# A change to a kernel

A Trainium2 kernel in raw Bass. Each change is traced through the code before it is run; then its result is given, and at the end why.

## The inputs

From the reference program:

~~~python
D_MODEL = 1024
BATCH = 1
SEQ = 256
DEPTH = 1
CHUNK = 64
NORM_EPS = 1e-5
SB_HEADS = 8
SB_HEAD_DIM = 64
SB_WIDTH = SB_HEADS * SB_HEAD_DIM
Q_BLOCK = 128
POOL_WINDOWS = (2, 4, 8, 16)
POOL_GROUPS = len(POOL_WINDOWS)
POOL_GROUP_DIM = 128
POOL_WIDTH = POOL_GROUPS * POOL_GROUP_DIM
MIX_WIDTH = SB_WIDTH + POOL_WIDTH
IN_PROJ_WIDTH = 3 * SB_WIDTH + POOL_WIDTH
N_EXPERTS = 32
TOP_K = 4
D_FF = D_MODEL
SWIGLU_LIMIT = 7.0
SWIGLU_ALPHA = 1.702
EXPERT_BLOCK = 256
kernel_name = "stickbreak_pool_hybrid_moe"
_drawn_inputs = setup_inputs
def setup_inputs(seed: int = 0) -> dict:
    key = jax.random.key(seed)
    ks = jax.random.split(key, 17)
    f32 = jnp.float32
    nrm = lambda k, shape, s: jax.random.normal(k, shape, f32) * s
    L = DEPTH
    return {
        "x": jax.random.normal(ks[0], (BATCH, SEQ, D_MODEL), f32),
        "norm1_g": 1.0 + nrm(ks[1], (L, D_MODEL), 0.02),
        "w_in": nrm(ks[2], (L, D_MODEL, IN_PROJ_WIDTH), D_MODEL ** -0.5),
        "sb_norm_g": 1.0 + nrm(ks[3], (L, SB_WIDTH), 0.02),
        "w_pool": nrm(ks[4], (L, POOL_GROUPS, POOL_GROUP_DIM, POOL_GROUP_DIM), POOL_GROUP_DIM ** -0.5),
        "pool_scale": 1.0 + nrm(ks[5], (L, POOL_GROUPS, POOL_GROUP_DIM), 0.02),
        "w_out": nrm(ks[6], (L, MIX_WIDTH, D_MODEL), MIX_WIDTH ** -0.5),
        "norm2_g": 1.0 + nrm(ks[7], (L, D_MODEL), 0.02),
        "w_router": nrm(ks[8], (L, D_MODEL, N_EXPERTS), D_MODEL ** -0.5),
        "b_router": nrm(ks[9], (L, N_EXPERTS), 0.01),
        "w_gate_up": nrm(ks[10], (L, N_EXPERTS, D_MODEL, 2 * D_FF), D_MODEL ** -0.5),
        "b_gate_up": nrm(ks[11], (L, N_EXPERTS, 2 * D_FF), 0.02),
        "w_down": nrm(ks[12], (L, N_EXPERTS, D_FF, D_MODEL), D_FF ** -0.5),
        "b_down": nrm(ks[13], (L, N_EXPERTS, D_MODEL), 0.02),
        "final_norm_g": 1.0 + nrm(ks[14], (D_MODEL,), 0.02),
    }
def setup_inputs(seed=0):
    import zlib
    import numpy as np
    out = dict(_drawn_inputs(seed))
    spreads = {}
    factors = {'b_router': 2.869, 'b_gate_up': 6.653, 'b_down': 7.547, 'final_norm_g': 2.869}
    for name, (base, spread) in spreads.items():
        noise = np.random.default_rng([zlib.crc32(name.encode()), seed]).standard_normal(out[name].shape)
        drawn = base * np.exp(spread * noise) if base else spread * noise
        out[name] = __import__('jax').numpy.asarray(drawn.astype(out[name].dtype))
    for name, factor in factors.items():
        out[name] = (out[name] * factor).astype(out[name].dtype)
    return out
~~~

## The kernel

This version passes the check below. Parts that the changes do not touch are left out, as marked.

~~~python
from contextlib import ExitStack
import concourse.bass as bass
from concourse import mybir
F32 = mybir.dt.float32
I32 = mybir.dt.int32
BF16 = mybir.dt.bfloat16
ALU = mybir.AluOpType
ACT = mybir.ActivationFunctionType
AX_X = mybir.AxisListType.X
P = 128
EPS = 1e-5
TOP_K = 4
WINDOWS = (2, 4, 8, 16)
LIMIT = 7.0
ALPHA = 1.702
SLOTS = 64
SENTINEL = 2.0e38
TAKEN = 3.0e38
def build(nc, x, norm1_g, w_in, sb_norm_g, w_pool, pool_scale, w_out, norm2_g, w_router, b_router,
          w_gate_up, b_gate_up, w_down, b_down, final_norm_g, out):
    _, S, D = x.shape
    NIN = w_in.shape[2]
    _, NE, _, F2 = w_gate_up.shape
    F = F2 // 2
    SBW = sb_norm_g.shape[1]
    _, NG, GC, _ = w_pool.shape
    HD = 64
    TT = S // P
    KD = D // P
    KF = F // P
    NPAIR = SBW // P
    HALF = 512
    assert (S, D, F, NIN, NE, SBW, NG, GC) == (256, 1024, 1024, 2048, 32, 512, 4, 128)
    CHUNK = 2048
    RING = 16
    UP_CHUNKS = KD
    DOWN_CHUNKS = KF // 2
    PER_EXPERT = UP_CHUNKS + DOWN_CHUNKS
    BODY = 4
    NBODY = NE // BODY
    PER_BODY = BODY * PER_EXPERT
    GEN = PER_BODY // RING
    FIRST_SLOT = RING - 4
    assert PER_BODY % RING == 0 and UP_CHUNKS == 8 and DOWN_CHUNKS == 4
    def slot_of(n):
        return (FIRST_SLOT + n) % RING
# ... lines 47 to 51 left out
    with ExitStack() as ctx:
        def sb(name, shape, dt=F32):
            return ctx.enter_context(nc.sbuf_tensor(name, shape, dt))
        def sem(name):
            return ctx.enter_context(nc.semaphore(name))
# ... lines 57 to 61 left out
        WO_ROWS = (4, 6, 0, 2)
        xres = sb("xres", [P, TT, D])
        xn = sb("xn", [P, TT, D])
        area = sb("area", [P, 10240])
        def part(lo, n, a=None):
            v = area[:, lo:lo + n]
            return v if a is None else v.rearrange("p (a b) -> p a b", a=a)
        hT = part(0, KD * S, KD)
# ... lines 70 to 73 left out
        lw = [part(6208 + 768 * i, 768, 2) for i in range(2)]
# ... lines 75 to 89 left out
        bias = sb("bias", [4, 2, HALF])
# ... lines 91 to 99 left out
        before = sb("before", [P, P])
# ... lines 101 to 116 left out
        stat = sb("stat", [P, 16])
        epsc = sb("epsc", [P, 1])
        most = sb("most", [1, 2])
        flag = sb("flag", [1, 1], I32)
        bank = [ctx.enter_context(nc.psum_tensor(f"bank{i}", [P, HALF], F32)) for i in range(8)]
        G1, G2, SBG, PSC = vecT[:, 0:8], vecT[:, 8:16], vecT[:, 16:20], vecT[:, 20:24]
        BG, BU, BY, BM = bank[4], bank[5], bank[6], bank[7]
        x_in = [sem(f"x_in{i}") for i in range(TT)]
# ... lines 125 to 132 left out
        bias_in = [sem(f"bias_in{i}") for i in range(2)]
        chunks_used = sem("chunks_used")
        bias_used = sem("bias_used")
        out_done = sem("out_done")
        consts, ones_c, pool_c, iota_f, edge_c = map(sem, ("consts", "ones_c", "pool_c", "iota_f", "edge_c"))
        vec_t, vec_c = sem("vec_t"), sem("vec_c")
        ssq1 = sem("ssq1")
        warm = sem("warm")
        ssq, rtd, rinv, xn_ok = map(sem, ("ssq", "rtd", "rinv", "xn_ok"))
        tr, tr_c, tr_a, wrouter_c = map(sem, ("tr", "tr_c", "tr_a", "wrouter_c"))
        qk_ok, v_ok, u_ok, wo_half = map(sem, ("qk_ok", "v_ok", "u_ok", "wo_half"))
        q_c, k_c, v_c, v2_c, u_c = map(sem, ("q_c", "k_c", "v_c", "v2_c", "u_c"))
        win_add, win_out, mix_ok = map(sem, ("win_add", "win_out", "mix_ok"))
        z_ok, t1, t2, t3, l_add, l_ok, zc_ok, a_exp, a_ok, o_ok, o_c, sq_ok, ms_ok = map(
            sem, ("z_ok", "t1", "t2", "t3", "l_add", "l_ok", "zc_ok", "a_exp", "a_ok", "o_ok", "o_c",
                  "sq_ok", "ms_ok"))
        hs_rt, hs_inv, sbn = map(sem, ("hs_rt", "hs_inv", "sbn"))
# ... lines 150 to 164 left out
                  "n_acc"))
        last_ok, sum_ok, fsq, fadd, frt, finv, fin = map(
            sem, ("last_ok", "sum_ok", "fsq", "fadd", "frt", "finv", "fin"))
        def up_w(n, gu, half):
            lo = slot_of(n) * CHUNK + gu * F + half * HALF
            return ring[:, lo:lo + HALF]
        def down_w(n, s, half):
            lo = slot_of(n) * CHUNK + s * D + half * HALF
            return ring[:, lo:lo + HALF]
        block = ctx.enter_context(nc.Block())
        @block.sync
        def _(sp):
            for tt in range(TT):
                sp.dma_start(xres[:, tt, :], x[0, tt * P:(tt + 1) * P, :]).then_inc(x_in[tt], 16)
            for k in range(KD):
                sp.dma_start(w_qk[:, k, :], w_in[0, k * P:(k + 1) * P, 0:2 * SBW]).then_inc(
# ... lines 181 to 191 left out
            def load_expert(e, m0, first):
                r = m0 // PER_EXPERT
                if not first or r >= 2:
                    sp.wait_ge(bias_used, e - 1)
                sp.dma_start(bias[:, r % 2, :], rows["bgu"][bass.ds(e * 4, 4), :]).then_inc(
                    bias_in[r % 2], 16)
                if first and r == 2:
# ... lines 199 to 238 left out
        def _(pool):
# ... lines 240 to 272 left out
            for gr in range(NG):
                pool.wait_ge(u_c, gr // 2 + 1)
                src = uT[:, gr, :]
                for lev in range(gr + 1):
# ... lines 277 to 282 left out
                    g.tensor_tensor(dst[:, 16:16 + S], src[:, 16:16 + S], src[:, 16 - w:16 - w + S],
                                    ALU.add).then_inc(win_add, 1)
                    n += 1
                    src = dst
        @block.scalar
        def _(act):
            a = nc.scalar
            for i, (src, lo, n) in enumerate(((norm1_g, 0, 8), (norm2_g, 8, 8), (sb_norm_g, 16, 4),
                                              (pool_scale, 20, 4))):
                v = src[0, :, :] if len(src.shape) == 3 else src.rearrange("l (r c) -> (l r) c", c=P)
                act.dma_start(vecs[lo:lo + n, :], v).then_inc(vecs_in[i], 16)
            act.wait_ge(edge_c, 3)
            a.activation(stat[:, 15:16], epsc[:], ACT.Sqrt).then_inc(warm, 1)
            act.wait_ge(x_in[0], 16)
            a.activation(xn[:, 0, :], xres[:, 0, :], ACT.Square,
                         accum_out=stat[:, 0:1]).then_inc(ssq, 1)
            act.wait_ge(ssq, 1)
            a.activation(stat[:, 2:3], stat[:, 0:1], ACT.Sqrt, scale=1.0 / D,
                         bias=epsc[:]).then_inc(rtd, 1)
            act.wait_ge(ssq1, 1)
            a.activation(stat[:, 3:4], stat[:, 1:2], ACT.Sqrt, scale=1.0 / D,
                         bias=epsc[:]).then_inc(rtd, 1)
            act.dma_start(wpool[:], w_pool[0].rearrange("g c d -> c g d")).then_inc(wpool_in, 16)
            act.dma_start(wrouter[:], w_router[0].rearrange("(k p) e -> p k e", p=P)).then_inc(
                wrouter_in, 16)
            act.dma_start(brow[:], b_router.broadcast_to([P, NE])).then_inc(brow_in, 16)
            act.dma_start(wide[0:NE, :], b_down[0]).then_inc(bdown_in, 16)
            act.wait_ge(qk_ok, 1)
            for b in range(2):
                a.activation(qkT[:, 2 * b:2 * b + 2, :],
                             bank[b][:].rearrange("p (a t) -> p a t", a=2), ACT.Copy,
                             scale=float(HD) ** -0.5).then_inc(q_c, 1)
            def softplus_tail(j):
                t = lw[j % 2]
                act.wait_ge(z_ok, j + 1)
                if j >= 2:
                    act.wait_ge(zc_ok, j - 1)
                for h in range(2):
                    a.activation(t[:, h, :], bank[2 * (j % 2) + h][:, 0:384], ACT.Abs).then_inc(t1, 1)
                act.wait_ge(t1, 2 * j + 2)
                a.activation(t[:], t[:], ACT.Exp, scale=-1.0).then_inc(t2, 1)
                act.wait_ge(t2, j + 1)
                a.activation(t[:], t[:], ACT.Ln, bias=1.0).then_inc(t3, 1)
            def weights_exp(j):
                act.wait_ge(zc_ok, j + 1)
                if j >= 2:
                    act.wait_ge(o_ok, j - 1)
                for h in range(2):
                    a.activation(aw[j % 2][:, h, :], bank[2 * (j % 2) + h][:, 0:384],
                                 ACT.Exp).then_inc(a_exp, 1)
            def square_out(j):
                act.wait_ge(o_c, j + 1)
                if j >= 1:
                    act.wait_ge(ms_ok, j)
                a.activation(sq[:], mixT[j], ACT.Square).then_inc(sq_ok, 1)
            def pooled_out(b):
                act.wait_ge(pool_ok, b + 1)
                for g in (2 * b, 2 * b + 1):
                    a.activation(mixT[4 + g], bank[6 + b][:, (g % 2) * S:(g % 2 + 1) * S],
                                 ACT.Copy, scale=PSC[:, g:g + 1]).then_inc(poolT_ok, 1)
            softplus_tail(0)
            softplus_tail(1)
            act.wait_ge(v_ok, 1)
            a.activation(vtok[:, 0, :], bank[4][:], ACT.Copy).then_inc(v_c, 1)
            weights_exp(0)
            weights_exp(1)
            square_out(0)
            softplus_tail(2)
            square_out(1)
            softplus_tail(3)
            pooled_out(0)
            weights_exp(2)
            weights_exp(3)
            square_out(2)
            pooled_out(1)
            square_out(3)
            act.wait_ge(ms_ok, NPAIR)
            for b in range(2):
                a.activation(lw[b][:].rearrange("p a b -> p (a b)")[:, 0:HALF], bank[4 + b][:],
                             ACT.Sqrt, bias=epsc[:]).then_inc(hs_rt, 1)
            for tt in range(TT):
                act.wait_ge(x2_ok, 2 * tt + 2)
                a.activation(xn[:, tt, :], xres[:, tt, :], ACT.Square,
                             accum_out=stat[:, 4 + tt:5 + tt]).then_inc(ssq, 1)
                act.wait_ge(ssq, tt + 2)
                a.activation(stat[:, 6 + tt:7 + tt], stat[:, 4 + tt:5 + tt], ACT.Sqrt,
                             scale=1.0 / D, bias=epsc[:]).then_inc(rtd, 1)
            act.wait_ge(tr, 8)
            a.activation(h2T[:, 4:8, P:2 * P], bank[7][:].rearrange("p (k t) -> p k t", k=4),
                         ACT.Copy).then_inc(tr_a, 1)
            for tt in range(TT):
                act.wait_ge(ntop, tt + 1)
                a.activation(ex[:, tt, :], lg[:, tt, 0:NE], ACT.Exp,
                             bias=negtop[:, tt:tt + 1]).then_inc(ex_ok, 1)
            act.wait_ge(flag_ok, 1)
            crowded = act.value_load(flag[0:1, 0:1], min_val=0, max_val=1)
            def fast_expert(e, r):
                act.wait_ge(gc_ok, e + 1)
                a.activation(sig, gatec, ACT.Sigmoid, scale=ALPHA).then_inc(sig_ok, 1)
                act.wait_ge(hT_ok, e + 1)
                a.activation(hidT, BG[:].rearrange("p (j t) -> p j t", j=4), ACT.Copy).then_inc(hT_c, 1)
                act.wait_ge(chunks_used, (e + 1) * PER_EXPERT)
                lo = (r % 2) * SLOTS
                a.activation(ypair[lo:lo + SLOTS, 0:HALF], BY[0:SLOTS, :], ACT.Copy).then_inc(y_lo, 1)
            with act.If(crowded):
                with act.Fori(0, NE) as e:
                    for tt in range(TT):
                        for hf in range(2):
                            n = e * 4 + (2 * tt + hf + 1)
                            act.wait_ge(n_gc, n)
                            a.activation(sig, gatec, ACT.Sigmoid, scale=ALPHA).then_inc(n_sig, 1)
                            act.wait_ge(n_hT, n)
                            a.activation(hidT_all[:, 4 * hf:4 * hf + 4, :],
# ... lines 396 to 401 left out
            for tt in range(TT):
                for hf in range(2):
                    n = 2 * tt + hf
                    act.wait_ge(sum_ok, n + 1)
                    a.activation(xn[:, tt, hf * HALF:(hf + 1) * HALF],
                                 xres[:, tt, hf * HALF:(hf + 1) * HALF], ACT.Square,
                                 accum_out=stat[:, n:n + 1]).then_inc(fsq, 1)
                act.wait_ge(fadd, tt + 1)
                a.activation(stat[:, 10 + tt:11 + tt], stat[:, 8 + tt:9 + tt], ACT.Sqrt,
                             scale=1.0 / D, bias=epsc[:]).then_inc(frt, 1)
        @block.vector
        def _(dve):
# ... lines 414 to 420 left out
            v.memset(negones[:], -1.0).then_inc(edge_c, 1)
            v.memset(epsc[:], EPS).then_inc(edge_c, 1)
            v.memset(rank[:], -1.0).then_inc(edge_c, 1)
            v.memset(lg[:, :, NE:NE + 4], SENTINEL).then_inc(edge_c, 1)
# ... lines 425 to 428 left out
            dve.wait_ge(edge_c, 9)
            v.reciprocal(edge[:], edge[:]).then_inc(edge_c, 1)
            dve.wait_ge(edge_c, 10)
            for g in range(NG):
                v.tensor_scalar(edge[:, g, :], edge[:, g, :], float(WINDOWS[g]), None,
                                ALU.mult).then_inc(edge_c, 1)
            v.memset(gtab[:, :, :, 0:2], 0.0).then_inc(edge_c, 1)
            dve.wait_ge(x_in[1], 16)
            v.tensor_tensor_reduce(out=xn[:, 1, :], in0=xres[:, 1, :], in1=xres[:, 1, :], scale=1.0,
                                   scalar=0.0, op0=ALU.mult, op1=ALU.add,
                                   accum_out=stat[:, 1:2]).then_inc(ssq1, 1)
            def normalise(tt, nth, col):
                dve.wait_ge(rtd, nth)
                v.reciprocal(stat[:, col:col + 1], stat[:, col:col + 1]).then_inc(rinv, 1)
                dve.wait_ge(rinv, nth)
                v.tensor_scalar(xn[:, tt, :], xres[:, tt, :], stat[:, col:col + 1], None,
                                ALU.mult).then_inc(xn_ok, 1)
            def gained(nth, tt, kh, dst, gains):
                dve.wait_ge(tr, nth)
                v.tensor_tensor(
                    dst[:, 4 * kh:4 * kh + 4, tt * P:(tt + 1) * P],
                    bank[4 + 2 * tt + kh][:].rearrange("p (k t) -> p k t", k=4),
                    gains[:, 4 * kh:4 * kh + 4].unsqueeze(2).to_broadcast([P, 4, P]),
                    ALU.mult).then_inc(tr_c, 1)
            for tt in range(TT):
                normalise(tt, tt + 1, 2 + tt)
            dve.wait_ge(vec_t, 1)
            v.tensor_copy(vecT[:], bank[0][:, 0:24]).then_inc(vec_c, 1)
            dve.wait_ge(vec_c, 1)
            for tt in range(TT):
                for kh in range(2):
                    gained(2 * tt + kh + 1, tt, kh, hT, G1)
            dve.wait_ge(qk_ok, 1)
            for b in range(2):
                v.tensor_copy(qkT[:, 4 + 2 * b:6 + 2 * b, :],
                              bank[2 + b][:].rearrange("p (a t) -> p a t", a=2)).then_inc(k_c, 1)
            def frames_out(b):
                dve.wait_ge(u_ok, b + 1)
                v.tensor_copy(uT[:, 2 * b:2 * b + 2, 16:16 + S],
                              bank[6 + b][:].rearrange("p (a t) -> p a t", a=2)).then_inc(u_c, 1)
            def softplus_head(j):
                t = lw[j % 2]
                dve.wait_ge(t3, j + 1)
                for h in range(2):
                    v.scalar_tensor_tensor(out=t[:, h, :], in0=bank[2 * (j % 2) + h][:, 0:384],
                                           scalar=0.0, in1=t[:, h, :], op0=ALU.max,
                                           op1=ALU.add).then_inc(l_add, 1)
                dve.wait_ge(l_add, 2 * j + 2)
                for c in (0, 256):
                    v.tensor_tensor(t[:, :, c:c + P], t[:, :, c:c + P],
                                    before[:].unsqueeze(1).to_broadcast([P, 2, P]),
                                    ALU.mult).then_inc(l_ok, 1)
            def weights_mask(j):
                t = aw[j % 2]
                dve.wait_ge(a_exp, 2 * j + 2)
                for c in (0, 256):
                    for h in range(2):
                        v.scalar_tensor_tensor(out=t[:, h, c:c + P], in0=t[:, h, c:c + P], scalar=1.0,
                                               in1=before[:], op0=ALU.min,
                                               op1=ALU.mult).then_inc(a_ok, 1)
            def heads_out(j):
                dve.wait_ge(o_ok, j + 1)
                v.tensor_copy(mixT[j], bank[4 + j % 2][:, 0:S]).then_inc(o_c, 1)
            def pool_mix(g):
                w = win[g % 2]
                dve.wait_ge(win_add, (g + 1) * (g + 2) // 2)
                v.tensor_tensor(w[:, 16:32], w[:, 16:32], edge[:, g, :], ALU.mult).then_inc(win_out, 1)
                dve.wait_ge(win_out, g + 1)
                v.scalar_tensor_tensor(out=uT[:, g, 16:16 + S], in0=w[:, 16:16 + S],
                                       scalar=1.0 / WINDOWS[g], in1=uT[:, g, 16:16 + S],
                                       op0=ALU.mult, op1=ALU.subtract).then_inc(mix_ok, 1)
            dve.wait_ge(wrouter_in, 16)
            v.tensor_tensor(wrouter[:], wrouter[:], G2.unsqueeze(2).to_broadcast([P, KD, NE]),
                            ALU.mult).then_inc(wrouter_c, 1)
            dve.wait_ge(consts, 8)
            v.tensor_copy(before_b[:], before[:]).then_inc(wrouter_c, 1)
            dve.wait_ge(edge_c, 15)
            softplus_head(0)
            softplus_head(1)
            dve.wait_ge(v_ok, 1)
            v.tensor_copy(vtok[:, 1, :], bank[5][:]).then_inc(v2_c, 1)
            weights_mask(0)
# ... lines 511 to 519 left out
            weights_mask(2)
            weights_mask(3)
            pool_mix(2)
            heads_out(2)
            pool_mix(3)
            heads_out(3)
            for b in range(2):
                r = lw[b][:].rearrange("p a b -> p (a b)")[:, 0:HALF]
                dve.wait_ge(hs_rt, b + 1)
                v.reciprocal(r, r).then_inc(hs_inv, 1)
            for j in range(NPAIR):
                b, lo = j % 2, (0 if j >= 2 else S)
                r = lw[b][:].rearrange("p a b -> p (a b)")[:, lo:lo + S]
                dve.wait_ge(hs_inv, b + 1)
                v.scalar_tensor_tensor(out=mixT[j], in0=mixT[j], scalar=SBG[:, j:j + 1],
                                       in1=r, op0=ALU.mult, op1=ALU.mult).then_inc(sbn, 1)
            def residual(tt, hf):
                dve.wait_ge(wo_ok, 1 if tt == 0 else 2 + hf)
                v.tensor_tensor(xres[:, tt, hf * HALF:(hf + 1) * HALF],
                                xres[:, tt, hf * HALF:(hf + 1) * HALF], bank[2 * tt + hf][:],
                                ALU.add).then_inc(x2_ok, 1)
            def moved(nth, tt, kh):
                dve.wait_ge(tr, nth)
                v.tensor_copy(h2T[:, 4 * kh:4 * kh + 4, tt * P:(tt + 1) * P],
                              bank[4 + 2 * tt + kh][:].rearrange("p (k t) -> p k t", k=4)
                              ).then_inc(tr_c, 1)
            residual(0, 0)
            residual(0, 1)
# ... lines 548 to 555 left out
            for tt in range(TT):
                dve.wait_ge(lg_ok, tt + 1)
                v.scalar_tensor_tensor(out=lg[:, tt, 0:NE], in0=bank[tt][:, 0:NE],
                                       scalar=stat[:, 6 + tt:7 + tt], in1=brow[:], op0=ALU.mult,
                                       op1=ALU.add).then_inc(lg_c, 1)
                dve.wait_ge(lg_c, tt + 1)
                v.max(out=top8[:, tt, :], in_=lg[:, tt, 0:NE]).then_inc(mx, 1)
# ... lines 563 to 572 left out
            def pick_rows(q, p):
                for tt in range(TT):
                    for r in range(2):
                        d = v.tensor_scalar(pick[p][:, tt, r * SLOTS:(r + 1) * SLOTS],
                                            iota[:, 1:SLOTS + 1], rank[:, tt, bass.ds(2 * q + r, 1)], None,
                                            ALU.is_equal)
                d.then_inc(pick_ok, 1)
            def scatter_matrix(q, p):
                dve.wait_ge(info_ok, q + 1)
                v.tensor_copy(info[:], BM[:, 0:3]).then_inc(info_c, 1)
                dve.wait_ge(info_c, q + 1)
                for r in range(2):
                    lo = r * SLOTS
                    d = v.tensor_scalar(scat[p][lo:lo + SLOTS, :], iota[lo:lo + SLOTS, :],
                                        info[lo:lo + SLOTS, 2:3], info[lo:lo + SLOTS, r:r + 1],
                                        ALU.is_equal, ALU.mult)
                d.then_inc(scat_ok, 1)
            def gathered(q, p, kh, ready, done, src=BM):
                dve.wait_ge(ready, q + 1)
                v.tensor_tensor(xT[p][:, 4 * kh:4 * kh + 4, :],
                                src[:].rearrange("p (k t) -> p k t", k=4),
                                G2[:, 4 * kh:4 * kh + 4].unsqueeze(2).to_broadcast([P, 4, P]),
                                ALU.mult).then_inc(done, 1)
# ... lines 596 to 627 left out
            def swiglu(n, ready, gbank, ubank, gc, uc, sg, tm, hh):
                dve.wait_ge(ready[0], ready[1])
                v.tensor_scalar(gatec, gbank[:], LIMIT, None, ALU.min).then_inc(gc, 1)
                v.tensor_scalar(upc, ubank[:], LIMIT, -LIMIT, ALU.min, ALU.max).then_inc(uc, 1)
                dve.wait_ge(gc, n)
                dve.wait_ge(uc, n)
                v.scalar_tensor_tensor(out=act_t, in0=upc, scalar=1.0, in1=gatec, op0=ALU.add,
                                       op1=ALU.mult).then_inc(tm, 1)
                dve.wait_ge(tm, n)
                dve.wait_ge(sg, n)
                v.tensor_tensor(act_h, act_t, sig, ALU.mult).then_inc(hh, 1)
            def rows_out(e, r):
                dve.wait_ge(chunks_used, (e + 1) * PER_EXPERT)
                lo = (r % 2) * SLOTS
                v.tensor_copy(ypair[lo:lo + SLOTS, HALF:D], BY[SLOTS:P, :]).then_inc(y_hi, 1)
            def fast_pair(q, p):
                pick_rows(q + 1, 1 - p)
                swiglu(2 * q + 1, (chunks_used, q * (2 * PER_EXPERT) + UP_CHUNKS), BG, BU, gc_ok, uc_ok, sig_ok, t_ok, h_ok)
                scatter_matrix(q + 1, 1 - p)
                rows_out(2 * q, 0)
                swiglu(2 * q + 2, (chunks_used, q * (2 * PER_EXPERT) + (PER_EXPERT + UP_CHUNKS)), BG, BU, gc_ok, uc_ok, sig_ok, t_ok, h_ok)
                gathered(q + 1, 1 - p, 0, ga_ok, xa_ok)
                gathered(q + 1, 1 - p, 1, gb_ok, xb_ok)
                rows_out(2 * q + 1, 1)
# ... lines 652 to 683 left out
            with dve.Else():
# ... lines 685 to 689 left out
                for tt in range(TT):
                    for hf in range(2):
                        dve.wait_ge(last_ok, 2 * tt + hf + 1)
                        v.tensor_tensor(xres[:, tt, hf * HALF:(hf + 1) * HALF],
                                        xres[:, tt, hf * HALF:(hf + 1) * HALF],
                                        bank[2 * tt + hf][:], ALU.add).then_inc(sum_ok, 1)
            dve.wait_ge(fg_in, 16)
            for tt in range(TT):
                dve.wait_ge(fsq, 2 * tt + 2)
                v.tensor_tensor(stat[:, 8 + tt:9 + tt], stat[:, 2 * tt:2 * tt + 1],
                                stat[:, 2 * tt + 1:2 * tt + 2], ALU.add).then_inc(fadd, 1)
            for tt in range(TT):
                dve.wait_ge(frt, tt + 1)
                v.reciprocal(stat[:, 10 + tt:11 + tt], stat[:, 10 + tt:11 + tt]).then_inc(finv, 1)
                dve.wait_ge(finv, tt + 1)
                for hf in range(2):
                    v.scalar_tensor_tensor(out=xn[:, tt, hf * HALF:(hf + 1) * HALF],
                                           in0=xres[:, tt, hf * HALF:(hf + 1) * HALF],
                                           scalar=stat[:, 10 + tt:11 + tt],
                                           in1=wide[:, hf * HALF:(hf + 1) * HALF], op0=ALU.mult,
                                           op1=ALU.mult).then_inc(fin, 1)
        @block.tensor
        def _(pe):
            t = nc.tensor
            def mm(o, l, r, start=False, stop=False):
                return t.matmul(o, l, r, start=start, stop=stop, skip_group_check=True)
            def keep_warm(n):
                for _ in range(n):
                    mm(bank[3][:], ones[:], ones[:].unsqueeze(1).to_broadcast([P, 4, P]), start=True)
            pe.wait_ge(ones_c, 1)
            keep_warm(26)
            for i in range(4):
                pe.wait_ge(vecs_in[i], 16)
            pe.wait_ge(consts, 8)
            t.transpose(bank[0][:, 0:24], vecs[:], ident[0:24, 0:24]).then_inc(vec_t, 1)
            def turn(src, tt, halves=(0, 1)):
                for kh in halves:
                    for k in range(4):
                        lo = (4 * kh + k) * P
                        m = t.transpose(bank[4 + 2 * tt + kh][:, k * P:(k + 1) * P],
                                        src[:, tt, lo:lo + P], ident[:])
                    m.then_inc(tr, 1)
            for tt in range(TT):
                pe.wait_ge(xn_ok, tt + 1)
                turn(xn, tt)
            pe.wait_ge(tr_c, 3)
            for k in range(KD):
                if k == 4:
                    pe.wait_ge(tr_c, 4)
                pe.wait_ge(wqk_in[k], 16)
                for c in range(8):
                    m = mm(bank[c // 2][:, (c % 2) * S:(c % 2 + 1) * S],
                           w_qk[:, k, c * P:(c + 1) * P], hT[:, k, :],
                           start=(k == 0 and c % 2 == 0), stop=(k == KD - 1 and c % 2 == 1))
            m.then_inc(qk_ok, 1)
            def project_v():
                for k in range(KD):
                    if k % 4 == 0:
                        pe.wait_ge(wv_in[k // 4], 16)
                    for tt in range(TT):
                        m = mm(bank[4 + tt][:], hT[:, k, tt * P:(tt + 1) * P], w_v[:, k, :],
                               start=(k == 0), stop=(k == KD - 1))
                m.then_inc(v_ok, 1)
            def project_u(b):
                for k in range(KD):
                    if b == 0 and k % 4 == 0:
                        pe.wait_ge(wu_in[k // 4], 16)
                    for c in (2 * b, 2 * b + 1):
                        m = mm(bank[6 + b][:, (c % 2) * S:(c % 2 + 1) * S],
                               w_u[:, k, c * P:(c + 1) * P], hT[:, k, :],
                               start=(k == 0 and c % 2 == 0), stop=(k == KD - 1 and c % 2 == 1))
                m.then_inc(u_ok, 1)
            pe.wait_ge(q_c, 2)
            pe.wait_ge(k_c, 2)
            def scores(j):
                if j >= 2:
                    pe.wait_ge(a_exp, 2 * j - 2)
                for h in range(2):
                    zb = bank[2 * (j % 2) + h]
                    q = qkT[h * HD:(h + 1) * HD, j, :]
                    kk = qkT[h * HD:(h + 1) * HD, NPAIR + j, :]
                    mm(zb[:, 0:S], kk[:, 0:P], q, start=True)
                    m = mm(zb[:, S:S + P], kk[:, P:S], q[:, P:S])
                m.then_inc(z_ok, 1)
            def after_sums(j):
                pe.wait_ge(l_ok, 2 * j + 2)
                for h in range(2):
                    zb = bank[2 * (j % 2) + h]
                    lt = lw[j % 2][:, h, :]
                    mm(zb[:, 0:S], negtri[:], lt[:, 0:S])
                    mm(zb[:, P:S], negones[:], lt[:, S:S + P])
                    m = mm(zb[:, S:S + P], negtri[:], lt[:, S:S + P], stop=True)
                m.then_inc(zc_ok, 1)
            def values(j):
                pe.wait_ge(a_ok, 4 * j + 4)
                if j >= 2:
                    pe.wait_ge(o_c, j - 1)
                for h in range(2):
                    hd = (2 * j + h) * HD
                    ob = bank[4 + j % 2][h * HD:(h + 1) * HD, :]
                    wt = aw[j % 2][:, h, :]
                    mm(ob[:, 0:S], vtok[:, 0, hd:hd + HD], wt[:, 0:S], start=True)
                    m = mm(ob[:, P:S], vtok[:, 1, hd:hd + HD], wt[:, S:S + P], stop=True)
                m.then_inc(o_ok, 1)
            def mean_squares(j):
                pe.wait_ge(sq_ok, j + 1)
                lo = 0 if j >= 2 else S
                mm(bank[4 + j % 2][:, lo:lo + S], headmean[:], sq[:], start=True,
                   stop=True).then_inc(ms_ok, 1)
            def map_pooled(b):
                if b == 0:
                    pe.wait_ge(wpool_in, 16)
                for g in (2 * b, 2 * b + 1):
                    pe.wait_ge(mix_ok, g + 1)
                    m = mm(bank[6 + b][:, (g % 2) * S:(g % 2 + 1) * S], wpool[:, g, :],
                           uT[:, g, 16:16 + S], start=(g % 2 == 0), stop=(g % 2 == 1))
                m.then_inc(pool_ok, 1)
            def output(tt, n, halves=(0, 1)):
# ... lines 808 to 812 left out
                else:
                    pe.wait_ge(sbn, k + 1)
                for hf in halves:
                    m = mm(bank[2 * tt + hf][:], mixT[k][:, tt * P:(tt + 1) * P],
                           w_o[:, n, hf * HALF:(hf + 1) * HALF], start=(n == 0),
                           stop=(n == KD - 1))
                return m
            pe.wait_ge(edge_c, 15)
            scores(0)
            scores(1)
            project_v()
            after_sums(0)
            after_sums(1)
            project_u(0)
            pe.wait_ge(v_c, 1)
            pe.wait_ge(v2_c, 1)
            values(0)
# ... lines 830 to 852 left out
            m.then_inc(wo_ok, 1)
            output(1, 4)
            output(1, 5)
            def logits(tt):
                for k in range(KD):
                    if tt == 0 and k % 4 == 0:
                        pe.wait_ge(tr_c, 5 + k // 4)
                    elif k == 0:
                        pe.wait_ge(tr_c, 7)
                    elif k == 4:
                        pe.wait_ge(tr_a, 1)
                    m = mm(bank[tt][:, 0:4 * NE], h2T[:, k, tt * P:(tt + 1) * P],
                           wrouter[:, k, :].unsqueeze(1).to_broadcast([P, 4, NE]),
                           start=(k == 0), stop=(k == KD - 1))
                m.then_inc(lg_ok, 1)
            pe.wait_ge(x2_ok, 1)
            turn(xres, 0, (0,))
# ... lines 870 to 890 left out
            def slot_info(q, p):
                for tt in range(TT):
                    m = mm(BM[:, 0:3], pick[p][:, tt, :], gtab[:, tt, bass.ds(q, 1), :].rearrange(
                        "p a b -> p (a b)"), start=(tt == 0), stop=(tt == 1))
                m.then_inc(info_ok, 1)
            def gather(q, p, kh, free, done, dst=BM):
                if free is not None:
                    pe.wait_ge(free, q + 1)
                for k in range(4):
                    f = (4 * kh + k) * P
                    for tt in range(TT):
                        m = mm(dst[:, k * P:(k + 1) * P], xn[:, tt, f:f + P], pick[p][:, tt, :],
                               start=(k == 0 and tt == 0), stop=(k == 3 and tt == 1))
                m.then_inc(done, 1)
# ... lines 905 to 913 left out
            def add_b_down():
                pe.wait_ge(bdown_in, 16)
                pe.wait_ge(gT_c, 1)
                for tt in range(TT):
                    for hf in range(2):
                        m = mm(bank[2 * tt + hf][:], gateT[:, tt * P:(tt + 1) * P],
                               wide[0:NE, hf * HALF:(hf + 1) * HALF], start=True)
                m.then_inc(bd_ok, 1)
            pe.wait_ge(flag_ok, 1)
            crowded = pe.value_load(flag[0:1, 0:1], min_val=0, max_val=1)
            def chunk_wait(i, m):
                pe.wait_ge(chunk_in[slot_of(m)], i * (16 * GEN) + 16 * (m // RING + 1))
            def combine(q, p):
                pe.wait_ge(scat_ok, q + 1)
                pe.wait_ge(y_lo, 2 * q + 2)
                pe.wait_ge(y_hi, 2 * q + 2)
                for tt in range(TT):
                    for hf in range(2):
                        m = mm(bank[2 * tt + hf][:], scat[p][:, tt * P:(tt + 1) * P],
                               ypair[:, hf * HALF:(hf + 1) * HALF])
                m.then_inc(comb_ok, 1)
# ... lines 935 to 989 left out
            def fast_body(i, first):
                for r in range(BODY):
                    q = i * 2 + r // 2
                    fast_expert(i, r, q, r // 2, not (first and r < 2))
            with pe.If(crowded):
                add_b_down()
                pe.wait_ge(xa_ok, 1)
                for tt in range(TT):
                    turn(xn, tt)
                pe.wait_ge(n_acc, 4)
                pe.wait_ge(tr_c, 11)
                def all_tokens(i, r):
                    e = i * BODY + r
                    m0 = r * PER_EXPERT
                    pe.wait_ge(bias_in[r % 2], i * 32 + 16 * (r // 2 + 1))
                    for tt in range(TT):
                        for b in range(4):
                            m = mm(bank[b][:], bsel[:, 2 + b, :], bias[:, r % 2, :], start=True)
                        if tt == TT - 1:
                            m.then_inc(bias_used, 1)
                        for k in range(KD):
                            if tt == 0:
                                chunk_wait(i, m0 + k)
                            for b in range(4):
                                m = mm(bank[b][:], h2T[:, k, tt * P:(tt + 1) * P],
                                       up_w(m0 + k, b // 2, b % 2), stop=(k == KD - 1))
                        m.then_inc(n_up, 1)
                        for hf in range(2):
                            n = e * 4 + (2 * tt + hf + 1)
                            pe.wait_ge(n_h, n)
                            if hf == 1:
                                pe.wait_ge(n_hTc, e * 4 + (2 * tt + 1))
                            for j in range(4):
                                m = t.transpose(BG[:, j * P:(j + 1) * P],
                                                act_h[:, j * P:(j + 1) * P], ident[:])
                            m.then_inc(n_hT, 1)
                        pe.wait_ge(n_hTc, e * 4 + (2 * tt + 2))
                        pe.wait_ge(n_acc, e * 4 + (2 * tt + 4))
                        for f in range(KF):
                            n = m0 + UP_CHUNKS + f // 2
                            if tt == 0 and f % 2 == 0:
                                chunk_wait(i, n)
                            for hf in range(2):
                                m = mm(bank[5 + hf][:], hidT_all[:, f, :], down_w(n, f % 2, hf),
                                       start=(f == 0), stop=(f == KF - 1))
                        if tt == 0:
                            m.then_inc(n_y, 1)
                        else:
                            m.then_inc(chunks_used, PER_EXPERT)
# ... lines 1039 to 1052 left out
_INS = ["x", "norm1_g", "w_in", "sb_norm_g", "w_pool", "pool_scale", "w_out", "norm2_g", "w_router",
        "b_router", "w_gate_up", "b_gate_up", "w_down", "b_down", "final_norm_g"]
def kernel(**inputs):
# ... lines 1056 to 1061 left out
    for name in _INS:
        a = _np.ascontiguousarray(inputs[name])
        arrays[f"in_{name}_dram"] = a
        args.append(nc.dram_tensor(f"in_{name}_dram", a.shape, _mybir.dt.from_np(a.dtype),
                                   kind="ExternalInput").ap())
    shape = tuple(inputs["x"].shape)
    args.append(nc.dram_tensor("out_0_dram", shape, _mybir.dt.float32, kind="ExternalOutput").ap())
# ... lines 1069 to 1072 left out
~~~

## The check

Each version is built for the chip and then run in the instruction-level simulator with its race detector on. The run must end, and the outputs must be finite and agree with the reference within bounds. A version can fail by a data race, a semaphore race, a deadlock, NaN or inf, wrong values, a read of memory that it has not written, or a refusal by the build. The simulator fills memory that was never written with NaN and refuses most reads of bytes that still belong to an earlier tile. The race detector takes semaphore waits and drains, with what follows from them, as order. Queue order serves between TensorE's matmuls and transposes, except in the row-tile case below; on another engine it does not order a compute instruction's write after an earlier compute instruction's read, whatever the distance. It also counts as data races, when nothing orders them, two engines on one PSUM bank and 32-partition quadrant, reads included; two matmuls from different row tiles of one tiling mode into one bank and quadrant; and two Pool instructions in which different Q7 cores both read or both write the same 16 partitions, the cores being counted from each operand's start partition. A wait on an engine's compute instruction covers its earlier compute instructions. Most reads of SBUF or PSUM bytes last written under another tensor's name are refused, padding included.

## Change 1, to the kernel above

~~~diff
--- before.py
+++ after.py
@@ -136,7 +136,6 @@
         out_done = sem("out_done")
         consts, ones_c, pool_c, iota_f, edge_c = map(sem, ("consts", "ones_c", "pool_c", "iota_f", "edge_c"))
         vec_t, vec_c = sem("vec_t"), sem("vec_c")
-        ssq1 = sem("ssq1")
         warm = sem("warm")
         ssq, rtd, rinv, xn_ok = map(sem, ("ssq", "rtd", "rinv", "xn_ok"))
         tr, tr_c, tr_a, wrouter_c = map(sem, ("tr", "tr_c", "tr_a", "wrouter_c"))
@@ -168,6 +167,9 @@
         def up_w(n, gu, half):
             lo = slot_of(n) * CHUNK + gu * F + half * HALF
             return ring[:, lo:lo + HALF]
+        def head_rms(j):
+            lo = 0 if j >= 2 else S
+            return lw[j % 2][:].rearrange("p a b -> p (a b)")[:, lo:lo + S]
         def down_w(n, s, half):
             lo = slot_of(n) * CHUNK + s * D + half * HALF
             return ring[:, lo:lo + HALF]
@@ -293,15 +295,20 @@
                 act.dma_start(vecs[lo:lo + n, :], v).then_inc(vecs_in[i], 16)
             act.wait_ge(edge_c, 3)
             a.activation(stat[:, 15:16], epsc[:], ACT.Sqrt).then_inc(warm, 1)
-            act.wait_ge(x_in[0], 16)
-            a.activation(xn[:, 0, :], xres[:, 0, :], ACT.Square,
-                         accum_out=stat[:, 0:1]).then_inc(ssq, 1)
-            act.wait_ge(ssq, 1)
-            a.activation(stat[:, 2:3], stat[:, 0:1], ACT.Sqrt, scale=1.0 / D,
-                         bias=epsc[:]).then_inc(rtd, 1)
-            act.wait_ge(ssq1, 1)
-            a.activation(stat[:, 3:4], stat[:, 1:2], ACT.Sqrt, scale=1.0 / D,
-                         bias=epsc[:]).then_inc(rtd, 1)
+            for tt in range(TT):
+                act.wait_ge(x_in[tt], 16)
+                a.activation(xn[:, tt, :], xres[:, tt, :], ACT.Square,
+                             accum_out=stat[:, tt:tt + 1]).then_inc(ssq, 1)
+                act.wait_ge(ssq, tt + 1)
+                a.activation(stat[:, 2 + tt:3 + tt], stat[:, tt:tt + 1], ACT.Sqrt, scale=1.0 / D,
+                             bias=epsc[:]).then_inc(rtd, 1)
+            act.wait_ge(vec_c, 1)
+            for tt in range(TT):
+                act.wait_ge(tr, 2 * tt + 2)
+                for k in range(4):
+                    a.activation(hT[:, 4 + k, tt * P:(tt + 1) * P],
+                                 bank[5 + 2 * tt][:, k * P:(k + 1) * P], ACT.Copy,
+                                 scale=G1[:, 4 + k:5 + k]).then_inc(tr_a, 1)
             act.dma_start(wpool[:], w_pool[0].rearrange("g c d -> c g d")).then_inc(wpool_in, 16)
             act.dma_start(wrouter[:], w_router[0].rearrange("(k p) e -> p k e", p=P)).then_inc(
                 wrouter_in, 16)
@@ -340,6 +347,11 @@
                 for g in (2 * b, 2 * b + 1):
                     a.activation(mixT[4 + g], bank[6 + b][:, (g % 2) * S:(g % 2 + 1) * S],
                                  ACT.Copy, scale=PSC[:, g:g + 1]).then_inc(poolT_ok, 1)
+            def head_root(j):
+                act.wait_ge(ms_ok, j + 1)
+                lo = 0 if j >= 2 else S
+                a.activation(head_rms(j), bank[4 + j % 2][:, lo:lo + S], ACT.Sqrt,
+                             bias=epsc[:]).then_inc(hs_rt, 1)
             softplus_tail(0)
             softplus_tail(1)
             act.wait_ge(v_ok, 1)
@@ -350,21 +362,21 @@
             softplus_tail(2)
             square_out(1)
             softplus_tail(3)
+            head_root(0)
+            head_root(1)
             pooled_out(0)
             weights_exp(2)
             weights_exp(3)
             square_out(2)
             pooled_out(1)
             square_out(3)
-            act.wait_ge(ms_ok, NPAIR)
-            for b in range(2):
-                a.activation(lw[b][:].rearrange("p a b -> p (a b)")[:, 0:HALF], bank[4 + b][:],
-                             ACT.Sqrt, bias=epsc[:]).then_inc(hs_rt, 1)
+            head_root(2)
+            head_root(3)
             for tt in range(TT):
                 act.wait_ge(x2_ok, 2 * tt + 2)
                 a.activation(xn[:, tt, :], xres[:, tt, :], ACT.Square,
                              accum_out=stat[:, 4 + tt:5 + tt]).then_inc(ssq, 1)
-                act.wait_ge(ssq, tt + 2)
+                act.wait_ge(ssq, tt + 3)
                 a.activation(stat[:, 6 + tt:7 + tt], stat[:, 4 + tt:5 + tt], ACT.Sqrt,
                              scale=1.0 / D, bias=epsc[:]).then_inc(rtd, 1)
             act.wait_ge(tr, 8)
@@ -433,10 +445,6 @@
                 v.tensor_scalar(edge[:, g, :], edge[:, g, :], float(WINDOWS[g]), None,
                                 ALU.mult).then_inc(edge_c, 1)
             v.memset(gtab[:, :, :, 0:2], 0.0).then_inc(edge_c, 1)
-            dve.wait_ge(x_in[1], 16)
-            v.tensor_tensor_reduce(out=xn[:, 1, :], in0=xres[:, 1, :], in1=xres[:, 1, :], scale=1.0,
-                                   scalar=0.0, op0=ALU.mult, op1=ALU.add,
-                                   accum_out=stat[:, 1:2]).then_inc(ssq1, 1)
             def normalise(tt, nth, col):
                 dve.wait_ge(rtd, nth)
                 v.reciprocal(stat[:, col:col + 1], stat[:, col:col + 1]).then_inc(rinv, 1)
@@ -456,8 +464,7 @@
             v.tensor_copy(vecT[:], bank[0][:, 0:24]).then_inc(vec_c, 1)
             dve.wait_ge(vec_c, 1)
             for tt in range(TT):
-                for kh in range(2):
-                    gained(2 * tt + kh + 1, tt, kh, hT, G1)
+                gained(2 * tt + 1, tt, 0, hT, G1)
             dve.wait_ge(qk_ok, 1)
             for b in range(2):
                 v.tensor_copy(qkT[:, 4 + 2 * b:6 + 2 * b, :],
@@ -523,16 +530,12 @@
             heads_out(2)
             pool_mix(3)
             heads_out(3)
-            for b in range(2):
-                r = lw[b][:].rearrange("p a b -> p (a b)")[:, 0:HALF]
-                dve.wait_ge(hs_rt, b + 1)
-                v.reciprocal(r, r).then_inc(hs_inv, 1)
             for j in range(NPAIR):
-                b, lo = j % 2, (0 if j >= 2 else S)
-                r = lw[b][:].rearrange("p a b -> p (a b)")[:, lo:lo + S]
-                dve.wait_ge(hs_inv, b + 1)
+                dve.wait_ge(hs_rt, j + 1)
+                v.reciprocal(head_rms(j), head_rms(j)).then_inc(hs_inv, 1)
+                dve.wait_ge(hs_inv, j + 1)
                 v.scalar_tensor_tensor(out=mixT[j], in0=mixT[j], scalar=SBG[:, j:j + 1],
-                                       in1=r, op0=ALU.mult, op1=ALU.mult).then_inc(sbn, 1)
+                                       in1=head_rms(j), op0=ALU.mult, op1=ALU.mult).then_inc(sbn, 1)
             def residual(tt, hf):
                 dve.wait_ge(wo_ok, 1 if tt == 0 else 2 + hf)
                 v.tensor_tensor(xres[:, tt, hf * HALF:(hf + 1) * HALF],
@@ -717,7 +720,7 @@
                 for _ in range(n):
                     mm(bank[3][:], ones[:], ones[:].unsqueeze(1).to_broadcast([P, 4, P]), start=True)
             pe.wait_ge(ones_c, 1)
-            keep_warm(26)
+            keep_warm(20)
             for i in range(4):
                 pe.wait_ge(vecs_in[i], 16)
             pe.wait_ge(consts, 8)
@@ -732,24 +735,25 @@
             for tt in range(TT):
                 pe.wait_ge(xn_ok, tt + 1)
                 turn(xn, tt)
-            pe.wait_ge(tr_c, 3)
+            pe.wait_ge(tr_c, 2)
             for k in range(KD):
                 if k == 4:
-                    pe.wait_ge(tr_c, 4)
+                    pe.wait_ge(tr_a, 8)
                 pe.wait_ge(wqk_in[k], 16)
                 for c in range(8):
                     m = mm(bank[c // 2][:, (c % 2) * S:(c % 2 + 1) * S],
                            w_qk[:, k, c * P:(c + 1) * P], hT[:, k, :],
                            start=(k == 0 and c % 2 == 0), stop=(k == KD - 1 and c % 2 == 1))
             m.then_inc(qk_ok, 1)
-            def project_v():
-                for k in range(KD):
+            def project_v(steps):
+                for k in steps:
                     if k % 4 == 0:
                         pe.wait_ge(wv_in[k // 4], 16)
                     for tt in range(TT):
                         m = mm(bank[4 + tt][:], hT[:, k, tt * P:(tt + 1) * P], w_v[:, k, :],
                                start=(k == 0), stop=(k == KD - 1))
-                m.then_inc(v_ok, 1)
+                if k == KD - 1:
+                    m.then_inc(v_ok, 1)
             def project_u(b):
                 for k in range(KD):
                     if b == 0 and k % 4 == 0:
@@ -759,8 +763,6 @@
                                w_u[:, k, c * P:(c + 1) * P], hT[:, k, :],
                                start=(k == 0 and c % 2 == 0), stop=(k == KD - 1 and c % 2 == 1))
                 m.then_inc(u_ok, 1)
-            pe.wait_ge(q_c, 2)
-            pe.wait_ge(k_c, 2)
             def scores(j):
                 if j >= 2:
                     pe.wait_ge(a_exp, 2 * j - 2)
@@ -818,9 +820,12 @@
                            stop=(n == KD - 1))
                 return m
             pe.wait_ge(edge_c, 15)
+            project_v(range(0, 1))
+            pe.wait_ge(q_c, 2)
+            pe.wait_ge(k_c, 2)
             scores(0)
             scores(1)
-            project_v()
+            project_v(range(1, KD))
             after_sums(0)
             after_sums(1)
             project_u(0)
@@ -856,11 +861,11 @@
             def logits(tt):
                 for k in range(KD):
                     if tt == 0 and k % 4 == 0:
-                        pe.wait_ge(tr_c, 5 + k // 4)
+                        pe.wait_ge(tr_c, 3 + k // 4)
                     elif k == 0:
-                        pe.wait_ge(tr_c, 7)
+                        pe.wait_ge(tr_c, 5)
                     elif k == 4:
-                        pe.wait_ge(tr_a, 1)
+                        pe.wait_ge(tr_a, 9)
                     m = mm(bank[tt][:, 0:4 * NE], h2T[:, k, tt * P:(tt + 1) * P],
                            wrouter[:, k, :].unsqueeze(1).to_broadcast([P, 4, NE]),
                            start=(k == 0), stop=(k == KD - 1))
@@ -997,7 +1002,7 @@
                 for tt in range(TT):
                     turn(xn, tt)
                 pe.wait_ge(n_acc, 4)
-                pe.wait_ge(tr_c, 11)
+                pe.wait_ge(tr_c, 9)
                 def all_tokens(i, r):
                     e = i * BODY + r
                     m0 = r * PER_EXPERT
~~~

### Trace

1. Hunks in order.
   - `ssq1` is deleted.
   - `head_rms(j)` is added, a view of `lw[j % 2]`, flat columns 0:256 or 256:512.
   - ACT now does both first-norm squares and roots (`ssq`, `rtd`, `stat` columns 0 to 3). It then evacuates banks 5 and 7 into `hT[:, 4:8]` with `tr_a`.
   - `head_root(j)` is added. Calls 0 and 1 come after `softplus_tail(3)`, calls 2 and 3 at the end. The later `ssq` wait becomes `tt + 3`.
   - DVE loses its square of tile 1. In the first norm `gained` runs only for kh = 0. Reciprocals are taken per head pair.
   - PE: `keep_warm(20)`; waits on `tr_c` 2 and `tr_a` 8; `project_v` is split, with step 0 before the `q_c`/`k_c` waits.
   - The `logits` waits become `tr_c` 3, 4, 5 and `tr_a` 9. The crowded path waits `tr_c` 9.

2. First norm. ACT waits `x_in[0]`, squares into xn[:,0] with stat column 0, `ssq` = 1, root into column 2, `rtd` = 1. For tt = 1: `x_in[1]`, column 1, `ssq` = 2, column 3, `rtd` = 2. DVE `normalise(1, 2, 3)` waits `rtd` 2, which covers ACT's `x_in[1]` wait and its write of xn[:,1]. The removed DVE wait on `x_in[1]` is therefore replaced. The second norm gives `ssq` 3 and 4 against `tt + 3` = 3 and 4, and `rtd` 3 and 4.

3. Are the gains present when ACT reads `G1[:, 4 + k:5 + k]`? `act.wait_ge(vec_c, 1)` follows DVE's copy into `vecT`, so yes. A per-partition scale on a Copy from PSUM is the form `pooled_out` uses, and the Trainium skill page "ScalarE: Activation LUTs" allows a [128,1] pointer scale. `turn` gives `tr` = 2 after bank 5 and 4 after bank 7; ACT waits `2 * tt + 2` = 2 and 4. DVE waits `tr` 1 and 3 for banks 4 and 6. No bank has two engines on it.

4. Does the longer ACT prefix hang? `vec_c` needs `vec_t`, hence `vecs_in` (issued by ACT before any wait) and `consts`. It also needs DVE past `normalise`, which needs `rtd` 2, already given. `tr` 4 needs `xn_ok` 2. In the printed lines nothing here depends on the wpool, wrouter, brow or bdown DMAs now issued later.

5. QK projection. PE waits `tr_c` 2: hT[:, 0:4] of both token tiles is written, and bank 0 has been read by the `vec_c` copy earlier on DVE. At k = 4 it waits `tr_a` 8, that is 2 × 4 increments. All of `hT` is ready, and banks 5 and 7 are released.

6. `project_v(range(0, 1))` writes banks 4 and 5 with start=True. Bank 4's last reader is under `tr_c` 2 and bank 5's under `tr_a` 8. Meanwhile ACT and DVE read banks 0 to 3. `scores(0)` still comes after `q_c` 2 and `k_c` 2. The second call runs k = 1 to 7, waits `wv_in[1]` at 4 and increments `v_ok` once at 7. For k = 0 the test `k == KD - 1` is false. Scores touch other banks, so the open group survives. Part of the sync queue's waits for w_v is left out.

7. Counts of `tr_c`: before, 4 + 3 = 7, then 11 on the crowded path. Now 2 + 3 = 5, then 9. Logits wait 3 and 4 for tile 0, 5 for tile 1, and `tr_a` 9 = 8 + 1. All agree.

8. `head_root` and PSUM. `head_root(0)` reads bank 4 columns 256:512. Can `values(2)` write bank 4 meanwhile? It waits `a_ok` 12, which follows `weights_exp(2)`, behind `head_root(0)` and `(1)` on ACT, so completion of `a_exp` covers those reads. `values(3)` in bank 5 closes the same way. `head_root(2)` reads bank 4 columns 0:256 after `ms_ok` 3 while `mean_squares(3)` uses bank 5. The next use of bank 4, `turn(xres, 0, (0,))`, waits `x2_ok` 1, behind `sbn` and `hs_rt` 4.

9. `head_root` and its destination. `head_rms(0)` is lw[0] flat 256:512 and `head_rms(1)` is lw[1] flat 256:512. A row of `lw` is 2 × 384, so this covers h = 0 columns 256:384 and h = 1 columns 0:128. Who else uses these bytes then?
   - `softplus_tail(2)` fills lw[0] and `softplus_tail(3)` fills lw[1] (`a.activation(t[:], t[:], ACT.Ln, bias=1.0)`).
   - `softplus_head(2)` and `(3)` on DVE rework them after `t3` 3 and 4.
   - `after_sums(2)` and `(3)` on PE read them after `l_ok` 6 and 8, then give `zc_ok` 3 and 4.

   The overwrite is safe only after `zc_ok` 3 for lw[0] and 4 for lw[1].

10. What has ACT waited for at `head_root(0)`? `square_out(1)` waited `ms_ok` 1. `softplus_tail(3)` waited `z_ok` 4, `zc_ok` 2, `t1` 8 and `t2` 4. `head_root(0)` waits `ms_ok` 1 and `head_root(1)` waits `ms_ok` 2. None is `zc_ok` 3 or 4. In the old code the root came after `weights_exp(3)`, whose `zc_ok` 4 wait released both `lw` buffers. That protection is now behind the write.

11. Could `ms_ok` carry the order? Only if PE issues `mean_squares(0)` after `after_sums(2)`, and `mean_squares(1)` after `after_sums(3)`. The PE lines after `values(0)` are left out. The printed ones give this: `square_out(1)` waits `ms_ok` 1 and precedes `softplus_tail(3)`, so `mean_squares(0)` must precede `after_sums(3)`. It may stand on either side of `after_sums(2)`. Standing after it would hold ACT's `softplus_tail(3)` behind DVE's `softplus_head(2)`, an unattractive order. `mean_squares(1)` needs only `sq_ok` 2, given before `softplus_tail(3)` starts, so it is ready before `after_sums(3)`.

12. If PE uses the earlier places, `head_root(1)` stores roots into lw[1] right behind the Ln, while DVE reads and rewrites the same bytes on `t3` 4. No wait orders them, and the later `after_sums(3)` would subtract roots in place of softplus values. The detector would report the pair first.

13. Hang side: `head_root(1)` needs `mean_squares(1)` issued before `values(2)` on PE. If PE had `values(2)` first, a cycle would form through `weights_exp(2)`. The left-out lines decide this too. The upper-half placement for j < 2 suggests those sums come before `values(2)`.

14. DVE tail: `hs_rt` j + 1, `hs_inv` j + 1 and `sbn` are consistent for j = 0 to 3, and `head_rms` names the same columns ACT wrote.

15. Weighing. Counts, banks and the front end all close. The open place is the early write into live `lw` buffers, which lost its `zc_ok` 4 protection and rests only on the unseen position of the mean-square matmuls. The likely positions leave it unordered, so a data race on `lw` is forecast. A hang is less likely, and a pass needs the favourable PE order.

Verdict before the run: it fails with a data race (chance of passing: 36 in 100).

### Result

The version failed with a data race.

~~~text
RaceCondition: Single-core race (core 0)
WRITE(area) without proper synchronization with prior op READ(area) which is PE instruction #192, but this WRITE is only synchronized with PE instructions through #170.
Prior Instruction I-1693 :  PE Matmult out=[dt.float32@bank0_set+256:[[512, 128], [1, 128]]] in=[dt.float32@area_set+6464:[[10240, 128], [1, 128]], dt.float32@negtri_set:[[128, 128], [1, 128]]] start_tensor_calc=False stop_tensor_calc=True tile_size=(128, 128) tile_position=(0, 0) 
Current Instruction I-818 : ACT Activation wait:S[ms_ok]>=1 out=[dt.float32@area_set+6464:[[10240, 128], [1, 256]]] in=[dt.float32@bank4_set+256:[[512, 128], [1, 256]], dt.float32@epsc_set:[[1, 128], [1, 1]], 1, 0] func=ActivationFunctionType.Sqrt  update:S[hs_rt]++1
~~~

## Trying a fix

Steps 9 to 12 found it: `head_root(0)` (I-818, `ms_ok` 1) writes area 6464 onward, synchronised through PE #170 only, while `after_sums(2)`, #192, reads there. Both early roots need `zc_ok` 3 or 4, yet here `head_root(0)` is to stay ahead of `weights_exp(2)` and `head_root(1)` ahead of `weights_exp(3)`, which release banks 4 and 5.

~~~diff
--- before.py
+++ after.py
@@ -350,4 +350,6 @@
             def head_root(j):
                 act.wait_ge(ms_ok, j + 1)
+                if j < 2:
+                    act.wait_ge(zc_ok, j + 3)
                 lo = 0 if j >= 2 else S
                 a.activation(head_rms(j), bank[4 + j % 2][:, lo:lo + S], ACT.Sqrt,
@@ -363,8 +365,8 @@
             square_out(1)
             softplus_tail(3)
+            pooled_out(0)
             head_root(0)
+            weights_exp(2)
             head_root(1)
-            pooled_out(0)
-            weights_exp(2)
             weights_exp(3)
             square_out(2)
~~~

Each early root now follows the last PE read of its `lw` buffer, and still precedes the exponentials that lead to `values(2)` and `values(3)`, so banks 4 and 5 stay ordered. The `zc_ok` waits ask nothing that the next `weights_exp` did not ask. A hang remains possible if `mean_squares(1)` is issued after `values(3)`, which is unlikely. No count changes; a fault hidden in left-out lines is the larger risk, and a pass is likelier. Chance of passing: 86 in 100.

The patched version passed the check.

The run confirms that the patch cures the race under the check; the patched version was not run on a chip. It keeps both early roots, but `head_root(0)` can no longer overlap `after_sums(2)`, nor `head_root(1)` either `after_sums(2)` or `after_sums(3)`, and `pooled_out(0)` now stands ahead of them. The waits and the reorder were not tested apart. A separate root buffer would be another place to mend.

## Why change 1 failed

The deciding rule comes from the message, and the Trainium skill's architecture page also says engines are ordered only by semaphores. Before the change the roots came after `weights_exp(3)`, whose wait for `zc_ok` 4 released both `lw` buffers. On a chip an early root could replace softplus values that DVE or PE still needs, so harm is possible; not run.

The trace in hindsight. The forecast was right. Steps 9 to 11 decided it: live `lw` columns, and ACT's waits stopping at `zc_ok` 2.

Step 12 named the wrong pair: "head_root(1) stores roots into lw[1] ... The detector would report the pair first". The report names `head_root(0)` on `lw[0]` against a PE read.

Steps 11 and 12 rested on left-out PE lines. The message settles the first placement: coverage through #170 stops short of #192, so `mean_squares(0)` precedes `after_sums(2)`. The hang in step 13 stays open for the order as first written: the patched version puts `head_root(1)` after `weights_exp(2)`, so that cycle cannot form there. Its pass bears out the counts of steps 2 to 8 as far as the check goes.

To carry over. When an engine's write into a reused buffer is moved earlier, list the waits it used to stand behind, here `zc_ok` 4 in `weights_exp(3)`, and check that those left, with queue order only where the check accepts it, still place the write after every earlier read and write of those bytes.
